# A change to a kernel

A Trainium2 kernel in raw Bass. Each change is traced through the code before it is run; then its result is given, and at the end why.

## The inputs

From the reference program:

~~~python
D_MODEL = 1024
BATCH = 1
SEQ = 512
DEPTH = 2
HEAD_DIM = 64
D_MIX = D_MODEL
RWKV_HEADS = (3 * D_MIX) // (8 * HEAD_DIM)
D_RWKV = RWKV_HEADS * HEAD_DIM
ATTN_HEADS = (3 * D_MIX) // (8 * HEAD_DIM)
D_ATTN = ATTN_HEADS * HEAD_DIM
D_CONV = D_MIX - D_RWKV - D_ATTN
DECAY_LORA = 32
ICLR_LORA = 32
GATE_LORA = 64
CONV_WIDTH = 31
DILATED_PATTERNS = ((128, 1), (512, 4), (2048, 16))
ATTN_BLOCK = 128
D_FF = 2816
NORM_EPS = 1e-6
RWKV_GN_EPS = 64e-5
CONV_LN_EPS = 1e-5
D_SHIFT = 3 * D_RWKV + DECAY_LORA + ICLR_LORA + GATE_LORA
D_IN = D_SHIFT + 3 * D_ATTN + 2 * D_CONV
N_A = DEPTH // 2
N_B = DEPTH - N_A
MEM_LEN = 256
MEM_HEADS = 4
MEM_DH = D_MODEL // (2 * MEM_HEADS)
MEM_WIDTH = MEM_HEADS * MEM_DH
GLA_HEADS = 4
GLA_DV = D_MODEL // (2 * GLA_HEADS)
GLA_DK = GLA_DV // 2
GLA_QK = GLA_HEADS * GLA_DK
GLA_V = GLA_HEADS * GLA_DV
GLA_RANK = 16
GLA_TAU = 16.0
GLA_CHUNK = 64
NSA_HEADS = 8
NSA_GROUPS = 2
NSA_HPG = NSA_HEADS // NSA_GROUPS
CMP_BLOCK = 32
EPS = 1e-6
def setup_inputs(seed=0):
    out = dict(first_inputs(seed))
    for name, value in second_inputs(seed + 1).items():
        if name != "x":
            out[name + "_2"] = value
    return out
def setup_inputs(seed=0):
    import zlib
    import numpy as np
    out = dict(_drawn_inputs(seed))
    spreads = {}
    factors = {'rwkv_w2': 3.643,
     'rwkv_ln_b': 5.383,
     'attn_q_norm': 4.761,
     'attn_k_norm': 4.672,
     'conv_dw_b': 2.773,
     'conv_ln_b': 5.671,
     'g_mix_2': 4.487,
     'g_ffn_2': 3.788,
     'g_mem_2': 8.0,
     'conv_b_2': 8.0,
     'a_b_alpha_2': 8.0,
     'a_g_head_2': 8.0,
     'g_kv_2': 8.0,
     'pe_k_2': 8.0,
     'pe_v_2': 34.752,
     'g_final_2': 7.939}
    for name, (base, spread) in spreads.items():
        noise = np.random.default_rng([zlib.crc32(name.encode()), seed]).standard_normal(out[name].shape)
        drawn = base * np.exp(spread * noise) if base else spread * noise
        out[name] = __import__('jax').numpy.asarray(drawn.astype(out[name].dtype))
    for name, factor in factors.items():
        out[name] = (out[name] * factor).astype(out[name].dtype)
    return out
~~~

## The kernel

This version passes the check below. Parts that the changes do not touch are left out, as marked.

~~~python
import math
from contextlib import ExitStack, contextmanager
from dataclasses import dataclass
from typing import Any
import numpy as np
import concourse.bass as bass
from concourse import mybir
F32 = mybir.dt.float32
F32R = mybir.dt.float32r
ALU = mybir.AluOpType
ACT = mybir.ActivationFunctionType
AX = mybir.AxisListType
P = 128
D = 1024
T = 512
NT = T // P
KD = D // P
FF = 2816
KF = FF // P
# ... lines 20 to 25 left out
CV = 2
TAPS = 31
# ... lines 28 to 31 left out
NORMED_FIRST = 12
# ... lines 33 to 36 left out
HALF = T // 2
QUARTER = KD // 2 * P
SHIFTED = 10
NGC = T // GC
NCMP = 31
NEG = -1e30
def columns(widths):
    at, out = 0, {}
# ... lines 45 to 85 left out
class Phases:
# ... lines 87 to 90 left out
    def phase(self, *names):
        nc = self.nc
        own = self.FIRST + self.SIZE * (self.n % 2)
# ... lines 94 to 96 left out
        with ExitStack() as ctx:
            sems = [ctx.enter_context(nc.semaphore(f"{n}_{self.n}", num=own + i)) for i, n in enumerate(names)]
            block = ctx.enter_context(nc.Block())
# ... lines 100 to 102 left out
            yield (block, *sems)
@dataclass
class Product:
# ... lines 106 to 127 left out
    def place(self, i):
        return i if self.order is None else self.order[i]
    def paired_next(self):
        return self.kind == "residual" and self.next_gain is not None and self.next.kind == "gated"
# ... lines 132 to 138 stand in the diff
    def makes_beside(self, i):
        if self.kind != "projected" or self.next is None or self.next.gain is None:
# ... lines 141 to 152 stand in the diff
    return out
def residual(weights, source, factor, next_gain):
    return Product("residual", weights, KD, source, factor=factor, next_gain=next_gain)
def projected(weights, m, source, dst, n=T, gain=None, same_norm=False, beside=(), order=None, heads=False, decays=False, arranges=False):
    return Product("projected", weights, m, source, n=n, dst=dst, gain=gain, same_norm=same_norm, beside=beside, order=order, heads=heads, decays=decays, arranges=arranges)
class Core:
    SLOTS = 3
    SLOT = 4 * QUARTER
# ... lines 161 to 167 left out
    AT_TEMPS = AT_SMALL + SMALL
    N_TEMPS = max(align(NCB), 8 * T + 8)
    AT_WORK = AT_TEMPS + N_TEMPS
# ... lines 171 to 178 stand in the diff
    AT_BIG = AT_WORK + 53 * T
    AT_MIX = AT_BIG + align(M_IN * (T + 1))
    def __init__(self, nc, ctx, dram):
        self.nc, self.dram, self.phases, self.chains = nc, dram, Phases(nc), 0
        base = -(-nc.sbuf_base // 32) * 32
        at = lambda name, shape, offset, dt=F32: nc.alloc_sbuf_tensor_at(name, shape, dt, offset=base + 4 * offset)
# ... lines 185 to 192 left out
        self.masks = at("masks", [P, NCB], self.AT_TEMPS)
        self.tile_raw = at("raw_tiles", [P, self.SLOTS, self.SLOT], self.AT_WORK)
        self.tile_lo = at("tile_lo", [P, self.SLOTS, self.SLOT], self.AT_WORK, F32R)
# ... lines 196 to 204 stand in the diff
        self.hid_lo = at("hid_lo", [P, KF // 2, T], self.AT_HID + KF // 2 * T, F32R)
        self.turn_raw = at("turn_raw", [P, KD // 2, 4 * HALF], self.AT_TURN + 4 * (KD // 2) * HALF)
        self.open_squared = at("open_squared", [P, KD, T], self.AT_HID)
        self.fresh = at("fresh", [P, KD, T], self.AT_SUM_HI)
# ... lines 209 to 219 left out
        (self.par2_landed, self.consts_landed, self.par1_landed, self.half_landed, self.half_hi, self.half_split,
         self.cleared) = (ctx.enter_context(nc.semaphore(name, num=222 + KD + k)) for k, name in enumerate(opening))
        self.slot_sems = [[ctx.enter_context(nc.semaphore(f"raw_slot{r}_{s}", num=100 + 4 * s + r)) for r in range(4)] for s in range(2)]
# ... lines 223 to 245 left out
        at = j + first
# ... lines 247 to 251 left out
    def chain(self, products, source, gain=None, at_start=(), prefetched=0):
        nc, banks, R = self.nc, self.banks, self.SLOTS
        landed = self.slot_sems[self.chains % 2]
# ... lines 255 to 258 left out
        if source == "x":
            turns, fed, summed_sets = KD // 2, KD, 1
        for k, p in enumerate(products):
# ... lines 262 to 283 left out
            if p.kind == "gated":
                pairs += p.m
                tapped += 3 * p.m + 1 if p.taps is not None else 0
            beside += len(p.beside)
            p.beside_landed = 16 * beside
            frees += len(p.blocked) if p.kind == "gated" else p.m
        units = [(p, i) for p in products for i in range(p.m)]
        last = len(units) - 1
        is_pair = lambda u: 0 <= u <= last and units[u][0].kind == "gated"
# ... lines 293 to 299 stand in the diff
            if p.kind == "gated":
                self.multiplied_before.append(multiplied_so_far)
                multiplied_so_far += 6 if in_blocks(u) else 1
            frees += in_blocks(u) or not is_pair(u)
            self.frees.append(frees)
        bank_read = lambda u: (own["prod_ready"], units[u][0].pairs + units[u][1] + 1) if is_pair(u) and not in_blocks(u) else (bank_free, self.frees[u])
        names = ("unit_done", "multiplied", "hi_ready", "tile_split", "bank_free", "added_up", "sum_hi_ready", "sum_split", "kept", "read_out", "up_made",
# ... lines 307 to 310 left out
        with self.phases.phase(*names) as (block, *sems):
# ... lines 312 to 316 left out
            nth = lambda u: self.nth_blocked[units[u][0].pairs + units[u][1]]
            @block.sync
            def _(sp):
# ... lines 320 to 323 left out
                for u, (p, i) in enumerate(units):
                    name, at, kc = p.weights
                    if u >= prefetched:
                        if u >= R:
                            sp.wait_ge(unit_done, u - R + 1)
                        n = self.SLOT if p.kind == "gated" else kc * P
                        sp.dma_start(self.tile_raw[:, u % R, 0:n], self.weight_part(name, at, p.stride * i)).then_inc(landed[u % R], 16)
# ... lines 331 to 350 left out
            def _(pe):
# ... lines 352 to 364 left out
                def tile(u, p, i):
                    hi, lo = self.sources(p.source)
                    ready = own["hid_ready"] if p.source == "hid" else src_ready
                    bank = banks[u % 2][:, 0:p.n]
# ... lines 369 to 377 left out
                    mm.then_inc(unit_done, 1)
                    if i == 0 and p.normed:
                        sum_of_squares(p)
                def straight_pair(u, p, i):
                    up_bank, gate_bank = self.whole_banks(u)
                    one = lambda at, block, j: at[:, block * QUARTER + j * P:block * QUARTER + (j + 1) * P]
                    opens = source == "x" and u == 0
                    if opens:
                        pe.wait_ge(self.half_split, 1)
                    for bank, blocks in ((gate_bank, (0, 1)), (up_bank, (3, 2))):
                        if not (opens and blocks[0] == 0):
                            pe.wait_ge(tile_split, u + 1)
                        for c in range(KD):
# ... lines 391 to 395 left out
                            nc.tensor.matmul(bank, wh, self.src_lo[:, c, :], start=False, stop=False)
                            mm = nc.tensor.matmul(bank, wl, self.src_hi[:, c, :], start=False, stop=(c == KD - 1))
                        mm.then_inc(multiplied if blocks[0] == 0 else unit_done, 1)
                        if blocks[0] == 0 and p.normed and i == (1 if u < 2 and source == "x" else 0):
                            sum_of_squares(p)
                def pair(u, p, i):
                    s, before = self.nth_blocked[p.pairs + i], self.multiplied_before[p.pairs + i]
                    half = lambda at, k: at[:, k * HALF:(k + 1) * HALF]
# ... lines 404 to 410 stand in the diff
                        for j in range(KD // 2):
                            (wh, wl), (hi, lo) = weights(block, j), by(j)
                            nc.tensor.matmul(bank, wh, hi, start=start and j == 0, stop=False, skip_group_check=True)
                            nc.tensor.matmul(bank, wh, lo, start=False, stop=False, skip_group_check=True)
                            mm = nc.tensor.matmul(bank, wl, hi, start=False, stop=(j == KD // 2 - 1), skip_group_check=True)
# ... lines 416 to 434 stand in the diff
                        pe.wait_ge(*bank_read(u - 2))
                    if p.in_blocks(i):
                        pair(u, p, i)
# ... lines 438 to 446 left out
            @block.scalar
            def _(act):
                def split_hi(u):
                    act.wait_ge(landed[u % R], 16 * (u // R + 1))
# ... lines 451 to 461 stand in the diff
                    act.wait_ge(self.consts_landed, 16)
                    nc.scalar.activation(rstd, banks[7][:, 0:p.n], ACT.Ln, bias=self.c("eps6"), scale=1.0 / D).then_inc(logged, 1)
                    act.wait_ge(logged, p.rstds)
                    nc.scalar.activation(rstd, rstd, ACT.Exp, scale=-0.5).then_inc(rstd_ready, 1)
                if source == "x":
                    self.open_activations(act, own, landed[0])
                else:
                    for k in range(KD):
                        nc.scalar.activation(self.hid_hi[:, k, :], self.mix[:, k, :], ACT.Copy).then_inc(src_hi_ready, 1)
                        if k == 0:
                            split_hi(0)
                for u, (p, i) in enumerate(units):
                    if u < last and not (source == "x" and u == 1):
                        split_hi(u + 1)
                    if p.in_blocks(i):
# ... lines 477 to 489 stand in the diff
                    if source == "x" and u < 4:
                        self.turns_hi(act, own, p, i)
                    if source == "x" and u == 0:
                        split_hi(2)
                    if i == 0 and p.normed:
# ... lines 495 to 508 left out
            @block.vector
            def _(dve):
                v = nc.vector
                def split_lo(u):
                    dve.wait_ge(hi_ready, u + 1)
                    if in_blocks(u):
# ... lines 515 to 526 stand in the diff
                    for k in range(KD):
                        dve.wait_ge(src_hi_ready, k + 1)
                        v.tensor_tensor(self.hid_lo[:, k, :], self.mix[:, k, :], self.hid_hi[:, k, :].bitcast(F32), ALU.subtract).then_inc(src_ready, 1)
                        if k == 0:
                            split_lo(0)
# ... lines 532 to 561 stand in the diff
                        dve.wait_ge(unit_done, u + 1)
                        v.tensor_tensor(p.dst[:, p.place(i), 0:p.n], banks[u % 2][:, 0:p.n], self.rstd_of(p), ALU.mult).then_inc(bank_free, 1)
                    made = p.makes_beside(i)
                    for c in made:
# ... lines 566 to 605 left out
    def norm_heads(self, dve, own, p, i):
        n = i - 4 - NORMED_FIRST
        if 0 <= n < self.HEAD_CHUNKS and n % 2:
            for m in (n - 1, n):
                one = self.pj(p.place(NORMED_FIRST + m))
# ... lines 611 to 614 left out
    def shift_tokens(self, pool, own, p):
        g, shifted = self.nc.gpsimd, own["shifted"]
        step = self.units("ring", 4, 1)[:, 0, :]
        pool.wait_ge(own["bank_free"], p.tiles + 1)
        g.memset(self.proj[:, :, 0:1], 0.0).then_inc(shifted, 1)
        for n in range(SHIFTED):
# ... lines 621 to 623 left out
            g.tensor_tensor(step, self.proj[:, c, 0:T], self.pj(c), ALU.subtract).then_inc(shifted, 1)
# ... lines 625 to 630 left out
    def prepared_memory(self, cc):
        one = lambda mem, i: self.units(mem, i, 1)[:, 0, :]
# ... lines 633 to 694 left out
    def prepare_vectors(self, dve, own, p, i):
        v, prepared = self.nc.vector, own["prepared"]
        ends = self.small[:, 0:RW * NCH].rearrange("p (c n) -> p c n", c=RW)
        for cc, first in enumerate(PREPARED_AT):
# ... lines 699 to 728 left out
            if i == first + 5:
# ... lines 730 to 734 left out
                v.scalar_tensor_tensor(val, sums[1][:, :], -1.0 / HD, val, ALU.mult, ALU.add).then_inc(prepared, 1)
# ... lines 736 to 753 left out
    def make_fresh(self, dve, own, p, c):
        one, fresh = self.make_source(p)
# ... lines 756 to 759 left out
        self.nc.vector.tensor_scalar(fresh[:, c % 2, :], one[:, c, :], p.gain[:, c:c + 1], None, ALU.mult).then_inc(own["made_fresh"], 1)
    def make_hi(self, act, own, p, c):
        one, fresh = self.make_source(p)
        hi, _ = self.sources(p.source)
        act.wait_ge(own["made_fresh"], p.made + c + 1)
        self.nc.scalar.activation(hi[:, c, :], fresh[:, c % 2, :], ACT.Copy).then_inc(own["made_hi"], 1)
# ... lines 766 to 769 left out
    def make_lo(self, dve, own, p, c):
        v = self.nc.vector
        one, fresh = self.make_source(p)
        hi, lo = self.sources(p.source)
        dve.wait_ge(own["made_hi"], p.made + c + 1)
        v.tensor_tensor(lo[:, c, :], fresh[:, c % 2, :], hi[:, c, :].bitcast(F32), ALU.subtract).then_inc(own["src_ready"], 1)
        if p.source == "mem":
            total = self.mem_temps[:, 3, :]
            dve.wait_ge(own["made_squared"], c + 1)
            if c == 0:
                v.tensor_copy(total, self.mem_temps[:, 2, :]).then_inc(own["made_sum"], 1)
            else:
                dve.wait_ge(own["made_sum"], c)
                v.tensor_tensor(total, total, self.mem_temps[:, 2, :], ALU.add).then_inc(own["made_sum"], 1)
    def pair_banks(self, u):
        first, carried, single = (self.banks[n] for n in ((1, 4, 5) if u % 2 else (0, 2, 3)))
        return first[:, 0:HALF], carried[:, 0:HALF], (single[:, 0:HALF], single[:, HALF:T])
# ... lines 787 to 812 stand in the diff
        prod = self.temps[:, 4 + n % 2, :]
        return prod[:, 0:HALF], prod[:, HALF:T]
    def keep_carried(self, act, own, u, p, i):
        n = p.pairs + i
        s, before = self.nth_blocked[n], self.multiplied_before[n]
        if n >= 2:
            act.wait_ge(own["hid_ready"], n - 1)
        act.wait_ge(own["multiplied"], before + 1)
        self.nc.scalar.activation(self.kept_halves(n)[1], self.pair_banks(u)[1], ACT.Copy).then_inc(own["kept"], 1)
    def keep_first(self, act, own, u, p, i):
# ... lines 823 to 835 stand in the diff
        tile = self.weight_part(name, at, 0)
        chunk = lambda k: sp.dma_start(self.x[:, k, :], dram["x"][:, k, :]).then_inc(self.x_landed[k], 16)
        sp.dma_start(self.par2[:, :], dram["par2"]).then_inc(self.par2_landed, 16)
        sp.dma_start(self.tile_raw[:, 0, 0:half], tile[:, 0:half]).then_inc(self.half_landed, 16)
        for k in range(4):
            chunk(k)
        sp.dma_start(self.tile_raw[:, 0, half:2 * half], tile[:, half:2 * half]).then_inc(landed, 16)
# ... lines 843 to 849 left out
    def open_sum(self, dve, own):
        v = self.nc.vector
        dve.wait_ge(own["x_squared"], 2)
        v.tensor_tensor(self.squares, self.open_squared[:, 0, :], self.open_squared[:, 1, :], ALU.add).then_inc(own["sum_done"], 1)
        for k in range(2, KD):
            dve.wait_ge(own["x_squared"], k + 1)
            dve.wait_ge(own["sum_done"], k - 1)
            v.tensor_tensor(self.squares, self.squares, self.open_squared[:, k, :], ALU.add).then_inc(own["sum_done"], 1)
        dve.wait_ge(self.consts_landed, 16)
        dve.wait_ge(self.par1_landed, 16)
    def open_activations(self, act, own, landed):
        nc, half = self.nc, self.SLOT // 2
# ... lines 862 to 864 left out
        nc.scalar.activation(self.tile_hi[:, 0, 0:half], self.tile_raw[:, 0, 0:half], ACT.Copy).then_inc(self.half_hi, 1)
        for k in range(KD):
            act.wait_ge(own["next_ready"], k + 1)
            nc.scalar.activation(self.src_hi[:, k, :], self.fresh[:, k, :], ACT.Copy).then_inc(own["next_hi"], 1)
            if k == 4:
                act.wait_ge(landed, 16)
                nc.scalar.activation(self.tile_hi[:, 0, half:2 * half], self.tile_raw[:, 0, half:2 * half], ACT.Copy).then_inc(own["hi_ready"], 1)
            if k >= KD // 2:
                self.open_square(act, own, k - KD // 2)
    def open_source(self, dve, own, gain):
        v, half = self.nc.vector, self.SLOT // 2
# ... lines 876 to 878 left out
        for k in range(KD + 1):
# ... lines 880 to 882 left out
            if k:
                dve.wait_ge(own["next_hi"], k)
                v.tensor_tensor(self.src_lo[:, k - 1, :], self.fresh[:, k - 1, :], self.src_hi[:, k - 1, :].bitcast(F32), ALU.subtract).then_inc(own["src_ready"], 1)
            if k == 0:
                dve.wait_ge(self.half_hi, 1)
                split(slice(0, half)).then_inc(self.half_split, 1)
            if k == 5:
                dve.wait_ge(own["hi_ready"], 1)
                split(slice(half, 2 * half)).then_inc(own["tile_split"], 1)
    def turns_hi(self, act, own, p, i):
        for j in p.turned_at(i):
            act.wait_ge(own["turned"], p.turns + j + 1)
            self.nc.scalar.activation(self.turn_hi[:, j, :], self.turn_raw[:, j, :], ACT.Copy).then_inc(own["turn_hi_ready"], 1)
    def make_turns(self, dve, own, p, i):
        v, step = self.nc.vector, own["turn_step"]
        half = lambda at, k: at[:, k * HALF:(k + 1) * HALF]
        dve.wait_ge(own["next_ready"], p.fresh + KD)
        for j in p.turned_at(i):
            early, late, raw, n = self.fresh[:, j, :], self.fresh[:, KD // 2 + j, :], self.turn_raw[:, j, :], p.turns + j
# ... lines 902 to 906 left out
            v.tensor_tensor(half(raw, 2), half(late, 0), half(raw, 0), ALU.subtract).then_inc(own["turned"], 1)
# ... lines 908 to 922 left out
    def add_residual(self, dve, own, p, i, u, between):
        v, bank, levelled = self.nc.vector, self.banks[u % 2], self.temps[:, 6, :]
        one, squared = self.x[:, i, :], self.temps[:, 3, :]
        dve.wait_ge(own["unit_done"], u + 1)
        if p.by_rstd:
            if p.added + i:
                dve.wait_ge(own["x_added"], p.added + i)
            v.tensor_tensor(levelled, bank[:, :], self.temps[:, 2, :], ALU.mult).then_inc(own["bank_free"], 1)
            dve.wait_ge(own["bank_free"], self.frees[u])
            v.scalar_tensor_tensor(one, levelled, float(p.factor), one, ALU.mult, ALU.add).then_inc(own["x_added"], 1)
        else:
            v.scalar_tensor_tensor(one, bank[:, :], float(p.factor), one, ALU.mult, ALU.add).then_inc(own["bank_free"], 1)
        if p.next_gain is not None:
            dve.wait_ge(*self.x_ready(own, p, i, u))
            fresh = self.fresh_of(p, i)
            v.tensor_scalar(fresh, one, p.next_gain[:, i:i + 1], None, ALU.mult).then_inc(own["next_ready"], 1)
            dve.wait_ge(own["next_hi"], p.fed + i + 1)
            v.tensor_tensor(self.src_lo[:, i, :], fresh, self.src_hi[:, i, :].bitcast(F32), ALU.subtract).then_inc(own["src_ready"], 1)
        between()
        if p.squared:
            dve.wait_ge(own["x_squared"], p.squares_before + i + 1)
            if i == 0:
                v.tensor_copy(self.squares, squared).then_inc(own["sum_done"], 1)
            else:
                dve.wait_ge(own["sum_done"], p.sums + i)
                v.tensor_tensor(self.squares, self.squares, squared, ALU.add).then_inc(own["sum_done"], 1)
    def open_gate(self, act, own, p, i):
        n = p.pairs + i
        one = self.temps[:, n % 2, :]
# ... lines 952 to 961 left out
        self.nc.vector.tensor_tensor(self.temps[:, n % 2, 0:HALF], self.pair_banks(u)[2][0], self.kept_halves(n)[0], ALU.add).then_inc(own["read_out"], 1)
# ... lines 963 to 967 left out
        self.nc.vector.tensor_tensor(gate[:, HALF:T], self.pair_banks(u)[0], self.kept_halves(n)[0], ALU.add).then_inc(own["read_out"], 1)
# ... lines 969 to 973 left out
    def level_gate(self, dve, own, p, i, source):
        v, n, at, rstd = self.nc.vector, p.pairs + i, p.offset + i, self.rstd_of(p)
        gate, raw, taps_done = self.temps[:, n % 2, :], self.gate_room[:, n % 2, :], own["taps_done"]
# ... lines 977 to 1021 left out
    def attention_pairs(self, pairs, scale, values=(), finish=False, ahead=None):
        nc, banks = self.nc, self.banks
        units = [(c, i, b) for c, pair in enumerate(pairs) for i in reversed(range(NT)) for b in range(len(pair["sets"]))]
        n, nb = len(units), len(pairs[0]["sets"])
        SE = self.units("arena", 22, 8).rearrange("p (s e) t -> p s e t", e=2)
# ... lines 1027 to 1038 left out
        with self.phases.phase(*names) as (block, *sems):
# ... lines 1040 to 1104 left out
            def _(act):
# ... lines 1106 to 1110 left out
                for s in range(n + 3):
                    if s < n:
                        for e in range(2):
                            act.wait_ge(biased, 2 * s + e + 1)
                            one = SE[:, s % 4, e, 0:keys[s]]
# ... lines 1116 to 1130 left out
            def _(pool):
                for u in range(n):
                    c, i, b = units[u]
                    pool.wait_ge(inverted, (2 if pairs[c].get("gates") is not None else 1) * (u + 1))
                    one = SE[:, u % 4, 0, 0:keys[u]]
                    nc.gpsimd.tensor_scalar(one, one, rec[:, 2 * u:2 * u + 1], None, ALU.mult).then_inc(normed_p, 1)
            @block.vector
            def _(dve):
# ... lines 1139 to 1145 left out
                def invert(u):
# ... lines 1147 to 1155 left out
                    one = SE[:, u % 4, 1, 0:keys[u]]
# ... lines 1157 to 1193 left out
    def p1(self, name, at=0, n=1):
# ... lines 1195 to 1202 left out
    def rwkv_chunks(self):
# ... lines 1204 to 1231 left out
        taps = [(j, c) for j in reversed(range(TAPS)) for c in range(CV)]
        names = ("multiplied", "kept_v", "kept_a", "stepped_0", "stepped_1", "added_0", "added_1", "ends_scaled", "term_ready", "added",
                 "y_ready", "squared", "var_sum")
        with self.phases.phase(*names) as (block, multiplied, kept_v, kept_a, stepped_0, stepped_1, added_0, added_1, ends_scaled, term_ready, added,
# ... lines 1236 to 1241 left out
            def _(pe):
                behind = None
                def half(at, lhs, rhs, e, c):
# ... lines 1245 to 1248 left out
                def product(name, cc, lhs, rhs, skip=0):
                    nonlocal behind
                    at = (name, cc)
                    if at in ring and ring.index(at) >= 5:
                        last = ring[ring.index(at) - 5]
# ... lines 1254 to 1271 left out
                def step(e, c):
# ... lines 1273 to 1460 left out
    def dilated_attention(self, ahead):
        vt = self.units("arena", 15, 3).rearrange("p u t -> p (u t)").rearrange("p (n f) -> p n f", f=AT * P)
        bias = self.units("arena", 6, 6)
        pairs = []
# ... lines 1465 to 1478 left out
    def load_ahead(self, sp, name, first, kc, n):
        landed = self.slot_sems[self.chains % 2]
        for j in range(n):
            sp.dma_start(self.tile_raw[:, j, 0:kc * P], self.weight_part(name, first, j)).then_inc(landed[j], 16)
    def finish_sums(self, pe, own, s):
        nc, bank = self.nc, self.banks[7]
# ... lines 1485 to 1521 left out
    def finish_vectors(self, dve, own, s):
# ... lines 1523 to 1526 left out
        if s == 1:
            dve.wait_ge(own["conv_mean"], 1)
            for c in range(CV):
                v.scalar_tensor_tensor(acc[:, c, :], self.banks[7][:, :], -1.0 / (CV * P), acc[:, c, :], ALU.mult, ALU.add).then_inc(own["conv_centred"], 1)
        if s in (5, 6, 7):
# ... lines 1532 to 1536 left out
            v.scalar_tensor_tensor(y[:, cc, :], y[:, cc, :], self.p1("ln_b", cc), bonus, ALU.add, ALU.add).then_inc(y_scaled, 1)
# ... lines 1538 to 1544 left out
    def conv_terms(self, act, taps, first, n, term_ready, added):
        z, acc, slots = self.conv_memory()
        for k in range(first, min(first + n, len(taps))):
# ... lines 1548 to 1554 left out
            else:
                self.nc.scalar.activation(slots[k % 4][:, 0:T - late], z[:, c, 0:T - late], ACT.Copy, scale=w).then_inc(term_ready, 1)
    def conv_sums(self, pool, taps, term_ready, added):
        _, acc, slots = self.conv_memory()
        for k, (j, c) in enumerate(taps):
# ... lines 1560 to 1563 left out
            else:
                if k >= CV:
                    pool.wait_ge(added, k - CV + 1)
                self.nc.gpsimd.tensor_tensor(acc[:, c, late:], acc[:, c, late:], slots[k % 4][:, 0:T - late], ALU.add).then_inc(added, 1)
    def first_mixers(self, layer):
        self.rwkv_chunks()
        self.dilated_attention(ahead=("w_out", layer * KD, KD, 2))
    def layer_products(self, layer):
# ... lines 1572 to 1578 stand in the diff
    def p2(self, name, at=0, n=1):
        a = PC2[name] + at
        return self.par2[:, a:a + n]
    def memory_products(self, layer):
        at = 19 * (T + 1)
# ... lines 1584 to 1587 left out
    def memory_attention(self, first, done, gla=False, nsa=False, ahead=None):
        nc, banks, scale = self.nc, self.banks, P ** -0.5
        n = 4 * NT
        SE, ET = (self.units(mem, at, 2).rearrange("p u t -> p (u t)").rearrange("p (s t) -> p s t", t=MEM_T)
# ... lines 1592 to 1596 left out
        with self.phases.phase(*names) as (block, *sems):
            own = dict(zip(names, sems))
            (scored, biased, exped, inverted, weighted, turned, copied_a, copied_v, weighed, out_done, values_turned, values_copied) = sems[0:12]
# ... lines 1600 to 1656 left out
            def _(act):
                for s in range(n + 5):
# ... lines 1659 to 1661 left out
                    if s < n:
                        act.wait_ge(biased, s + 1)
                        one = SE[:, s % 4, :]
# ... lines 1665 to 1765 left out
    def gla_units(self):
        flat = lambda w, f: self.units(*w).rearrange("p u t -> p (u t)").rearrange("p (n f) -> p n f", f=f)
        S = self.units("arena", 20, 8).rearrange("p u t -> p (u t)").rearrange("p (c n f) -> p c n f", c=2, f=P)
# ... lines 1769 to 1772 left out
        at = (2 * (c // 4 % 2) + cc) * P
# ... lines 1774 to 1776 left out
        Kh, Vt, S, A = self.gla_units()
# ... lines 1778 to 1832 left out
    def gla_activations(self, act, own, s, n):
# ... lines 1834 to 1837 left out
        if s == 0:
            act.wait_ge(own["kt_turned"], 1)
            nc.scalar.activation(Kh[:, :, 0:P], by_tile(banks[4]), ACT.Copy).then_inc(own["kt_copied_a"], 1)
        if s == 1:
            for h in (0, 2):
                act.wait_ge(own["v_turned"], h + 1)
                nc.scalar.activation(Vt[:, :, h * P:(h + 1) * P], by_tile(banks[4 + h]), ACT.Copy).then_inc(own["v_copied_a"], 1)
# ... lines 1845 to 1856 left out
    def gla_vectors(self, dve, own, s):
        v, banks = self.nc.vector, self.banks
        Kh, Vt, S, A = self.gla_units()
# ... lines 1860 to 1869 left out
        if s in (3, 4, 6, 7):
            first = 4 * (s - 3 - s // 5)
            for c in range(first, min(first + 4, NGC - 1)):
                dve.wait_ge(own["kv_product"], 1 + c // 8)
                for cc in range(2):
# ... lines 1875 to 1877 left out
                    else:
                        dve.wait_ge(own["scanned"], 2 * c + cc - 1)
                        v.scalar_tensor_tensor(S[:, cc, c + 1, :], S[:, cc, c, :], ends[:, cc, c:c + 1], kv, ALU.mult, ALU.add).then_inc(own["scanned"], 1)
# ... lines 1881 to 1889 left out
        if s in (14, 15):
            for h in (2 * s - 28, 2 * s - 27):
                dve.wait_ge(own["stored"], h + 1)
                v.scalar_tensor_tensor(self.mix[:, h, :], o[:, h, :], self.p2("g_head"), self.pj(8 + h), ALU.mult, ALU.mult).then_inc(own["opened"], 1)
# ... lines 1894 to 1896 left out
                dve.wait_ge(own["opened"], h + 1)
                v.tensor_tensor(self.mix[:, h, :], self.mix[:, h, :], rs[:, h, :], ALU.mult)
    def gla_layer(self):
# ... lines 1900 to 1906 stand in the diff
        kv = self.big[:, at:at + 6 * T].rearrange("p (n t) -> p n t", t=T)
        w1_k, w1_v = by_token(self.mix), by_token(self.units("ring", 0, 8))
        w2 = self.units("ring", 8, 1)[:, 0, 0:2 * P].rearrange("p (n f) -> p n f", f=P)
# ... lines 1910 to 1929 left out
    def blocks_memory(self, n):
        at = 10 * (T + 1) + 6 * T
        z = (self.ring[:, 9 * T:9 * T + 32 * NCMP] if n else self.big[:, at:at + 32 * NCMP]).rearrange("p (j g b) -> p j g b", g=2, b=NCMP)
        steps = [self.units("arena", 12 + 2 * i + n, 1)[0:2 * NCMP, 0, 0:256] for i in range(5)]
# ... lines 1934 to 1947 left out
        for half in range(2):
# ... lines 1949 to 1951 left out
    def nsa_sums(self, pe, own, s):
# ... lines 1953 to 1994 left out
        if s in (16, 17):
            S = self.weights_memory()[1]
# ... lines 1997 to 2001 left out
    def nsa_activations(self, act, own, s):
# ... lines 2003 to 2011 left out
        if s in (13, 14):
            S = self.weights_memory()[1]
            half = S[:, 2 * (s - 13):2 * (s - 12)].rearrange("p c i e w -> p (c i e) w")
# ... lines 2015 to 2020 left out
    def nsa_vectors(self, dve, own, s):
        v, banks, chain, cmp_chain, W = self.nc.vector, self.banks, own["chain"], own["cmp_chain"], GC
        bias, S, top, den, rec = self.weights_memory()
# ... lines 2024 to 2061 left out
                v.tensor_copy(out_k[r, w], banks[4][r, 0:NCMP]).then_inc(own["kept"], 1)
                v.tensor_copy(out_v[w, r], banks[5][0:NCMP, r]).then_inc(own["kept"], 1)
# ... lines 2064 to 2074 left out
        if s in (14, 15):
            g = s - 14
            steps = 6 + g * (3 + 2 * NT)
# ... lines 2078 to 2090 left out
    def nsa_layer(self):
# ... lines 2092 to 2097 left out
        pairs = []
# ... lines 2099 to 2132 left out
def build(nc, dram, parts=3):
    with ExitStack() as ctx:
        core = Core(nc, ctx, dram)
        p2 = lambda name, layer: core.p2(name, layer * KD, KD)
        core.chain(core.layer_products(0), source="x", gain=p2("norm_ffn1", 0), prefetched=1)
# ... lines 2138 to 2188 left out
        "down1": tiles_of(i["ffn1_w_down"], KF // 2),
        "w_in": tiles_of(i["w_in"], KD).reshape(2, M_IN, P, KD * P)[:, W_IN_ORDER].reshape(-1, P, KD * P),
# ... lines 2191 to 2195 left out
        "down3": tiles_of(i["w_down_2"], KF // 2),
# ... lines 2197 to 2218 left out
~~~

## The check

Each version is built for the chip and then run in the instruction-level simulator with its race detector on. The run must end, and the outputs must be finite and agree with the reference within bounds. A version can fail by a data race, a semaphore race, a deadlock, NaN or inf, wrong values, a read of memory that it has not written, or a refusal by the build. The simulator fills memory that was never written with NaN and refuses most reads of bytes that still belong to an earlier tile.

## Change 1, to the kernel above

~~~diff
--- before.py
+++ after.py
@@ -132,7 +132,7 @@
     def turned_at(self, i):
         if self.kind != "gated" or not self.normed:
             return ()
-        step = 1 if self.blocked == SLOW_BLOCKED else 2
+        step = 1 if self.blocked[0] > KD // 2 else 2
         return tuple(range(step * i, min(step * (i + 1), KD // 2)))
     def in_blocks(self, i):
         return self.kind == "gated" and i in self.blocked
@@ -141,12 +141,17 @@
             return ()
         first = 0 if self.next.source == "x" else 2
         return tuple(range(2 * (i - first), 2 * (i - first) + 2)) if first <= i < first + KD // 2 else ()
-EARLY_BLOCKED, SLOW_BLOCKED, LATE_BLOCKED = (3, 5, 7, 9), (5, 7, 9), (0, 2, 4, 6, 8, 10)
-def feed_forward(up, down, layer, factor, next_gain, taps=None, tap_bias=None, slow=False):
+EARLY_BLOCKED, OPEN_BLOCKED, LATE_BLOCKED = (3, 4, 6, 7, 9, 10), (5, 6, 8, 9), (0, 1, 3, 4, 6, 7, 9, 10)
+CONV_EARLY_BLOCKED, CONV_LATE_BLOCKED = (5, 7, 9), (0, 2, 4, 6, 8, 10)
+RING = 5
+def feed_forward(up, down, layer, factor, next_gain, taps=None, tap_bias=None, opens=False):
     half = KF // 2
     out = []
     for part in range(2):
-        blocked = LATE_BLOCKED if part else SLOW_BLOCKED if slow else EARLY_BLOCKED
+        if taps is not None:
+            blocked = CONV_LATE_BLOCKED if part else CONV_EARLY_BLOCKED
+        else:
+            blocked = LATE_BLOCKED if part else OPEN_BLOCKED if opens else EARLY_BLOCKED
         out.append(Product("gated", (up, layer * KF + part * half, KD), half, "x", same_norm=part == 1, blocked=blocked, offset=part * half, taps=taps, tap_bias=tap_bias))
         out.append(Product("residual", (down, layer * 2 * KD + part, half), KD, "hid", stride=2, factor=factor, by_rstd=True,
                            next_gain=next_gain if part else None, squared=part == 1))
@@ -171,8 +176,8 @@
     AT_HI = AT_WORK + SLOTS * SLOT
     AT_SRC = AT_HI + 2 * SLOT
     AT_SUM_HI = AT_SRC + 2 * KD * T
-    AT_SUM = AT_SUM_HI + SLOT
-    AT_HID = AT_SUM + SLOT
+    AT_SUM = AT_SUM_HI + RING * QUARTER
+    AT_HID = AT_SUM + RING * QUARTER
     AT_TURN = AT_HID + KF * T
     AT_END = AT_TURN + 2 * 4 * (KD // 2) * HALF
     AT_MEM = AT_WORK + 38 * T + T
@@ -196,9 +201,9 @@
         self.tile_hi = at("tile_hi", [P, 2, self.SLOT], self.AT_HI, F32R)
         self.src_hi = at("src_hi", [P, KD, T], self.AT_SRC, F32R)
         self.src_lo = at("src_lo", [P, KD, T], self.AT_SRC + KD * T, F32R)
-        self.sum_raw = at("sum_raw", [P, self.SLOT], self.AT_SUM)
-        self.sum_lo = at("sum_lo", [P, self.SLOT], self.AT_SUM, F32R)
-        self.sum_hi = at("sum_hi", [P, self.SLOT], self.AT_SUM_HI, F32R)
+        self.sum_raw = at("sum_raw", [P, RING, QUARTER], self.AT_SUM)
+        self.sum_lo = at("sum_lo", [P, RING, QUARTER], self.AT_SUM, F32R)
+        self.sum_hi = at("sum_hi", [P, RING, QUARTER], self.AT_SUM_HI, F32R)
         self.turn_hi = at("turn_hi", [P, KD // 2, 4 * HALF], self.AT_TURN, F32R)
         self.turn_lo = at("turn_lo", [P, KD // 2, 4 * HALF], self.AT_TURN + 4 * (KD // 2) * HALF, F32R)
         self.hid_hi = at("hid_hi", [P, KF // 2, T], self.AT_HID, F32R)
@@ -293,7 +298,6 @@
         in_blocks = lambda u: 0 <= u <= last and units[u][0].in_blocks(units[u][1])
         self.nth_blocked = {n: k for k, n in enumerate(p.pairs + i for p, i in units if p.in_blocks(i))}
         self.unit_blocked = [u for u in range(last + 1) if in_blocks(u)]
-        assert not any(in_blocks(u) and in_blocks(u + 1) for u in range(last))
         self.multiplied_before, self.frees = [], []
         multiplied_so_far = frees = 0
         for u, (p, i) in enumerate(units):
@@ -404,7 +408,7 @@
                     first_bank, carried, single = self.pair_banks(u)
                     one = lambda at, block, j: at[:, block * QUARTER + j * P:block * QUARTER + (j + 1) * P]
                     straight = lambda block, j: (one(self.tile_hi[:, u % 2, :], block, j), one(self.tile_lo[:, u % R, :], block, j))
-                    combined = lambda block, j: (one(self.sum_hi, block, j), one(self.sum_lo, block, j))
+                    combined = lambda block, j: (self.sum_place(self.sum_hi, s, block)[:, j * P:(j + 1) * P], self.sum_place(self.sum_lo, s, block)[:, j * P:(j + 1) * P])
                     source = lambda c, k: (half(self.src_hi[:, c, :], k), half(self.src_lo[:, c, :], k))
                     turn = lambda j, k: (half(self.turn_hi[:, j, :], k), half(self.turn_lo[:, j, :], k))
                     def product(bank, weights, block, by, start):
@@ -416,19 +420,21 @@
                         return mm
                     if i == p.blocked[0]:
                         pe.wait_ge(own["turn_ready"], p.turns + KD // 2)
-                    pe.wait_ge(sum_split, 2 * s + 1)
+                    pe.wait_ge(sum_split, 4 * s + 1)
                     product(carried, combined, 0, lambda j: turn(j, 3), True).then_inc(multiplied, 1)
                     pe.wait_ge(tile_split, u + 1)
                     product(first_bank, straight, 0, lambda j: source(j, 0), True).then_inc(multiplied, 1)
                     product(single[0], straight, 1, lambda j: source(4 + j, 0), True).then_inc(multiplied, 1)
                     pe.wait_ge(kept, 4 * s + 1)
+                    pe.wait_ge(sum_split, 4 * s + 2)
                     product(carried, combined, 1, lambda j: source(4 + j, 1), False).then_inc(multiplied, 1)
-                    pe.wait_ge(sum_split, 2 * s + 2)
+                    pe.wait_ge(sum_split, 4 * s + 3)
                     pe.wait_ge(kept, 4 * s + 2)
                     product(first_bank, combined, 2, lambda j: turn(j, 0), False).then_inc(multiplied, 1)
                     pe.wait_ge(read_out, 2 * s + 1)
                     product(single[1], straight, 2, lambda j: turn(j, 2), True).then_inc(multiplied, 1)
                     pe.wait_ge(read_out, 2 * s + 2)
+                    pe.wait_ge(sum_split, 4 * s + 4)
                     product(first_bank, combined, 3, lambda j: turn(j, 1), False).then_inc(unit_done, 1)
                 for u, (p, i) in enumerate(units):
                     if u >= 2:
@@ -451,11 +457,9 @@
                     if u >= 2:
                         act.wait_ge(unit_done, u - 1)
                     nc.scalar.activation(self.tile_hi[:, u % 2, 0:width(u)], self.tile_raw[:, u % R, 0:width(u)], ACT.Copy).then_inc(hi_ready, 1)
-                def split_sums_hi(u):
-                    for half in range(2):
-                        act.wait_ge(added_up, 4 * nth(u) + 3 + half)
-                        at = slice(2 * half * QUARTER, 2 * (half + 1) * QUARTER)
-                        nc.scalar.activation(self.sum_hi[:, at], self.sum_raw[:, at], ACT.Copy).then_inc(sum_hi_ready, 1)
+                def split_sum_hi(u, k):
+                    act.wait_ge(added_up, 4 * nth(u) + (1, 3, 2, 4)[k])
+                    nc.scalar.activation(self.sum_place(self.sum_hi, nth(u), k), self.sum_place(self.sum_raw, nth(u), k), ACT.Copy).then_inc(sum_hi_ready, 1)
                 def rstd_now(p):
                     rstd = self.rstd_of(p)
                     act.wait_ge(summed, p.rstds)
@@ -477,13 +481,22 @@
                         self.keep_carried(act, own, u, p, i)
                         if is_pair(u - 1):
                             self.hidden_hi(act, own, *units[u - 1])
+                        if in_blocks(u + 1):
+                            split_sum_hi(u + 1, 0)
                         self.keep_first(act, own, u, p, i)
-                        self.keep_late(act, own, u, p, i)
+                        self.keep_late(act, own, u, p, i, 0)
+                        if in_blocks(u + 1):
+                            split_sum_hi(u + 1, 1)
+                            split_sum_hi(u + 1, 2)
+                        self.keep_late(act, own, u, p, i, 1)
+                        if in_blocks(u + 1):
+                            split_sum_hi(u + 1, 3)
                     else:
                         if is_pair(u - 1):
                             self.hidden_hi(act, own, *units[u - 1])
                         if in_blocks(u + 1):
-                            split_sums_hi(u + 1)
+                            for k in range(4):
+                                split_sum_hi(u + 1, k)
                     if source == "x" and u == 0:
                         for k in range(KD // 2, KD):
                             self.open_square(act, own, k)
@@ -515,12 +528,14 @@
                         dve.wait_ge(added_up, 4 * (nth(u) + 1))
                     v.tensor_tensor(self.tile_lo[:, u % R, 0:width(u)], self.tile_raw[:, u % R, 0:width(u)],
                                     self.tile_hi[:, u % 2, 0:width(u)].bitcast(F32), ALU.subtract).then_inc(tile_split, 1)
-                def split_sums_lo(u, half):
-                    if in_blocks(u):
-                        at = slice(2 * half * QUARTER, 2 * (half + 1) * QUARTER)
-                        dve.wait_ge(sum_hi_ready, 2 * nth(u) + half + 1)
-                        v.tensor_tensor(self.sum_lo[:, at], self.sum_raw[:, at], self.sum_hi[:, at].bitcast(F32),
-                                        ALU.subtract).then_inc(sum_split, 1)
+                def split_sums_lo(u, ks):
+                    for k in ks if in_blocks(u) else ():
+                        lo, raw, hi = (self.sum_place(at, nth(u), k) for at in (self.sum_lo, self.sum_raw, self.sum_hi))
+                        dve.wait_ge(sum_hi_ready, 4 * nth(u) + k + 1)
+                        v.tensor_tensor(lo, raw, hi.bitcast(F32), ALU.subtract).then_inc(sum_split, 1)
+                def add_weights(u, steps):
+                    for k in steps if in_blocks(u) else ():
+                        self.add_weight(dve, own, landed[u % R], u, *units[u], k)
                 if source == "x":
                     self.open_source(dve, own, gain)
                 else:
@@ -532,30 +547,37 @@
                 for u, (p, i) in enumerate(units):
                     if is_pair(u - 1):
                         self.multiply_gate(dve, own, u - 1, *units[u - 1])
-                    if in_blocks(u + 1):
-                        self.add_weights(dve, own, landed[(u + 1) % R], u + 1, *units[u + 1])
-                    if u < last and not (source == "x" and u == 1):
+                    joined = in_blocks(u) and in_blocks(u + 1)
+                    add_weights(u + 1, (0,) if joined else range(4))
+                    if u < last and not joined and not (source == "x" and u == 1):
                         split_lo(u + 1)
                     if source == "x" and u == 0:
                         self.open_sum(dve, own)
                     if is_pair(u - 1):
                         self.hidden_lo(dve, own, *units[u - 1])
                     if p.in_blocks(i):
+                        if joined:
+                            split_sums_lo(u + 1, (0,))
                         self.first_half(dve, own, u, p, i)
+                        if joined:
+                            add_weights(u + 1, (1, 2))
                         self.scale_gate(dve, own, u, p, i)
+                        if joined:
+                            add_weights(u + 1, (3,))
+                            split_lo(u + 1)
+                            split_sums_lo(u + 1, (1, 2, 3))
                         continue
                     if p.kind == "gated":
                         if p.turned_at(i):
                             self.make_turns(dve, own, p, i)
                         if source == "x" and u == 0:
                             split_lo(2)
-                        split_sums_lo(u + 1, 0)
-                        split_sums_lo(u + 1, 1)
+                        split_sums_lo(u + 1, range(4))
                         self.scale_straight(dve, own, u, p, i)
                         continue
-                    split_sums_lo(u + 1, 0)
+                    split_sums_lo(u + 1, (0, 1))
                     if p.kind == "residual":
-                        self.add_residual(dve, own, p, i, u, lambda u=u: split_sums_lo(u + 1, 1))
+                        self.add_residual(dve, own, p, i, u, lambda u=u: split_sums_lo(u + 1, (2, 3)))
                     else:
                         if i == 0:
                             dve.wait_ge(rstd_ready, p.rstds)
@@ -787,26 +809,31 @@
     def whole_banks(self, u):
         up, gate = (1, 5) if u % 2 else (0, 3)
         return self.banks[up][:, :], self.banks[gate][:, :]
-    def add_weights(self, dve, own, landed, u, p, i):
-        v, s, R = self.nc.vector, self.nth_blocked[p.pairs + i], self.SLOTS
-        added_up = own["added_up"]
+    def sum_place(self, at, s, k):
+        return at[:, (4 * s + k) % RING, :]
+    def add_weight(self, dve, own, landed, u, p, i, step):
+        v, s, R, added_up = self.nc.vector, self.nth_blocked[p.pairs + i], self.SLOTS, own["added_up"]
         raw = lambda block: self.tile_raw[:, u % R, block * QUARTER:(block + 1) * QUARTER]
-        total = lambda block: self.sum_raw[:, block * QUARTER:(block + 1) * QUARTER]
-        dve.wait_ge(landed, 16 * (u // R + 1))
-        if p.normed and i == p.blocked[0]:
-            dve.wait_ge(own["turned"], p.turns + KD // 2)
-        if s:
-            dve.wait_ge(own["multiplied"], self.before_blocked(s - 1) + 1)
-        v.tensor_tensor(total(0), raw(3), raw(2), ALU.add).then_inc(added_up, 1)
-        if s:
-            dve.wait_ge(own["multiplied"], self.before_blocked(s - 1) + 5)
-        dve.wait_ge(added_up, 4 * s + 1)
-        v.tensor_tensor(total(2), total(0), raw(0), ALU.subtract).then_inc(added_up, 1)
-        dve.wait_ge(added_up, 4 * s + 2)
-        v.tensor_tensor(total(1), raw(1), total(2), ALU.subtract).then_inc(added_up, 1)
-        if s:
-            dve.wait_ge(own["unit_done"], self.unit_blocked[s - 1] + 1)
-        v.tensor_tensor(total(3), raw(0), raw(3), ALU.subtract).then_inc(added_up, 1)
+        total = lambda k: self.sum_place(self.sum_raw, s, k)
+        if step == 0:
+            dve.wait_ge(landed, 16 * (u // R + 1))
+            if p.normed and i == p.blocked[0]:
+                dve.wait_ge(own["turned"], p.turns + KD // 2)
+            if s >= 2:
+                dve.wait_ge(own["unit_done"], self.unit_blocked[s - 2] + 1)
+            v.tensor_tensor(total(0), raw(3), raw(2), ALU.add).then_inc(added_up, 1)
+        if step == 1:
+            if s:
+                dve.wait_ge(own["multiplied"], self.before_blocked(s - 1) + 4)
+            dve.wait_ge(added_up, 4 * s + 1)
+            v.tensor_tensor(total(2), total(0), raw(0), ALU.subtract).then_inc(added_up, 1)
+        if step == 2:
+            dve.wait_ge(added_up, 4 * s + 2)
+            v.tensor_tensor(total(1), raw(1), total(2), ALU.subtract).then_inc(added_up, 1)
+        if step == 3:
+            if s:
+                dve.wait_ge(own["multiplied"], self.before_blocked(s - 1) + 5)
+            v.tensor_tensor(total(3), raw(0), raw(3), ALU.subtract).then_inc(added_up, 1)
     def before_blocked(self, s):
         return self.multiplied_before[{k: n for n, k in self.nth_blocked.items()}[s]]
     def kept_halves(self, n):
@@ -823,13 +850,12 @@
         n = p.pairs + i
         act.wait_ge(own["multiplied"], self.multiplied_before[n] + 2)
         self.nc.scalar.activation(self.kept_halves(n)[0], self.pair_banks(u)[0], ACT.Copy).then_inc(own["kept"], 1)
-    def keep_late(self, act, own, u, p, i):
+    def keep_late(self, act, own, u, p, i, k):
         n = p.pairs + i
         _, carried, single = self.pair_banks(u)
-        for k, bank in enumerate((carried, single[1])):
-            act.wait_ge(own["multiplied"], self.multiplied_before[n] + 4 + 2 * k)
-            act.wait_ge(own["read_out"], 2 * self.nth_blocked[n] + 1 + k)
-            self.nc.scalar.activation(self.kept_halves(n)[0], bank, ACT.Copy).then_inc(own["kept"], 1)
+        act.wait_ge(own["multiplied"], self.multiplied_before[n] + 4 + 2 * k)
+        act.wait_ge(own["read_out"], 2 * self.nth_blocked[n] + 1 + k)
+        self.nc.scalar.activation(self.kept_halves(n)[0], (carried, single[1])[k], ACT.Copy).then_inc(own["kept"], 1)
     def open_loads(self, sp, p, landed):
         dram, half = self.dram, self.SLOT // 2
         name, at, _ = p.weights
@@ -1572,7 +1598,7 @@
         gains = lambda n: self.p2(n, layer * KD, KD)
         w_in = projected(("w_in", layer * M_IN, KD), M_IN, "x", self.proj[:, :, 1:T + 1], beside=self.masks_load(),
                          order=W_IN_ORDER, heads=True)
-        return *feed_forward("gu1", "down1", layer, 0.5, gains("norm_mix"), slow=layer == 0), w_in
+        return *feed_forward("gu1", "down1", layer, 0.5, gains("norm_mix"), opens=layer == 0), w_in
     def layer_end(self, layer, next_gain):
         w_out = residual(("w_out", layer * KD, KD), "mix", 1.0, self.p2("norm_ffn2", layer * KD, KD))
         return w_out, *feed_forward("gu2", "down2", layer, 0.5, next_gain)
@@ -1900,7 +1926,7 @@
         self.memory_attention(12, [self.mix[:, 4 + c, :] for c in range(4)], gla=True, ahead=("a_out", 0, KD, 2))
     def conv_ffn(self, layer, next_gain):
         taps = [self.p2("cw", (3 * layer + j) * KF, KF) for j in range(3)]
-        return feed_forward("gu3", "down3", layer, 1.0, next_gain, taps, self.p2("cb", layer * KF, KF), slow=True)
+        return feed_forward("gu3", "down3", layer, 1.0, next_gain, taps, self.p2("cb", layer * KF, KF))
     def nsa_places(self):
         by_token = lambda u: u.rearrange("p u t -> p (u t)").rearrange("p (j f) -> p j f", f=256)
         at = 10 * (T + 1)
~~~

### Trace

1. The diff, in order:
 - `turned_at`: the step test becomes `self.blocked[0] > KD // 2`.
 - Blocked tuples: adjacent blocked units now exist; `RING = 5`; `slow` becomes `opens`.
 - Layout: `AT_SUM` and `AT_HID` move by `RING * QUARTER` instead of `SLOT`. `sum_raw`, `sum_lo` and `sum_hi` become `[P, RING, QUARTER]`.
 - The assert against adjacent blocked units goes.
 - PE `pair`: combined weights come from `sum_place`; `sum_split` now counts 4 per unit.
 - ACT: `split_sum_hi(u, k)` works per quarter; `keep_late` takes `k`.
 - DVE: `split_sums_lo(u, ks)`, `add_weights(u, steps)` and a `joined` path interleaved with `first_half` and `scale_gate`.
 - `add_weight` has steps 0 to 3 with new waits. Callers are renamed.

2. `turned_at`. `KD // 2` is 4. `OPEN_BLOCKED` and `CONV_EARLY_BLOCKED` start at 5, so the step is 1 and turns fall at i = 0..3. `EARLY_BLOCKED` starts at 3, so the step is 2 and turns fall at i = 0, 1. Part 1 has `same_norm=True`; whether `normed` is then false depends on a line left out, as in the passing version. All turns precede the first blocked unit.

3. Space. `QUARTER` is 512 and `SLOT` 2048, so one quarter more in each of two buffers adds 1024 floats, 4 KiB per partition. The total depends on lines left out, including `AT_WORK` constants and the end of the layout. No printed line puts it over the limit, so no finding rests on it.

4. Do ring places get reused too early? Block k of blocked unit s sits at `(4 * s + k) % 5`, so its predecessor is global quarter 4s+k-5.
 - k=0: 4(s-2)+3, block 3 of s-2, read by the last product. Step 0 waits `unit_done` of `unit_blocked[s - 2]`.
 - k=1: 4(s-1)+0, read by product 1. Step 2 follows step 1's wait for `before + 4`.
 - k=2: 4(s-1)+1, read by product 4. Step 1 waits `before + 4`.
 - k=3: 4(s-1)+2, read by product 5. Step 3 waits `before + 5`.
 For s=1, places are 4,0,1,2; for s=2 they are 3,4,0,1. The reuse between units is covered, and `sum_hi` inherits it through `added_up`.

5. Do the counts agree? Steps write totals 0, 2, 1, 3, so `added_up` reaches 4s+1, +2, +3, +4. `split_sum_hi` waits on `(1, 3, 2, 4)[k]`, which matches. `sum_hi_ready` rises in k order 0..3, and lo waits on `4 * nth(u) + k + 1`. PE waits `sum_split` 4s+1 before block 0, +2 before block 1, +3 before block 2, +4 before block 3. All four match.

6. Can the joined path lock up? With u=5 and u+1=6, ACT takes hi 0 after `keep_carried`, and DVE has already issued step 0. ACT then does `keep_first` and `keep_late` 0, which needs `read_out` 2s+1 from `first_half`. Hi 1 and 2 need step 1 and step 2, whose only PE wait is product 4 of unit 5. Product 4 needs `kept` 4s+1 and unit 5's own `sum_split`. Step 3 needs product 5, which needs `kept` 4s+2. Both are reachable, and the printed lines show no cycle.

7. What does the joined DVE order do to the bytes of total(0)? The buffers are `sum_raw = at(..., self.AT_SUM)` and `sum_lo = at(..., self.AT_SUM, F32R)`, the same address. For u=5 in the opening chain (blocked 5, 6), unit 5 has s=0 and unit 6 has s=1. DVE issues:
 - `add_weights(u + 1, (0,))`: total(0) = raw(3)+raw(2) into place 4, `added_up` to 5.
 - `split_sums_lo(u + 1, (0,))`: lo(0) = sum_raw(0) - sum_hi(0), written over place 4, `sum_split` to 5.
 - `first_half` of unit 5.
 - `add_weights(u + 1, (1, 2))`: step 1 computes `v.tensor_tensor(total(2), total(0), raw(0), ALU.subtract)`, reading place 4.
 Place 4 now holds the small remainder of the sum. Formerly all four sums were complete before the first half was split. Thus total(2) becomes lo(0)-raw(0), and total(1) = raw(1)-total(2) inherits the error. Unit 6's products would use wrong weights.

8. Is that read at least ordered after the lo write? Step 1 waits for `multiplied` at before(0)+4 and `added_up` at 5. The latter is raised by step 0, before the lo write. Product 4 of unit 5 waits on `tile_split`, `kept` 1 and `sum_split` 1 and 2, all of unit 5; none is the fifth `sum_split` increment. The printed line of the first gate half adds `single[0]` and kept half 0, which ACT supplies by `keep_first`; ACT had waited only for `added_up` 5 through `split_sum_hi(u + 1, 0)`. The waits of `first_half` are left out, but its operands call for nothing beyond that. No wait on `sum_split` from DVE is printed anywhere.

9. Does the shared engine order the pair? The Trainium skill's VectorE page says the DRAIN does not make a same-engine read after write safe, though it also reports that one intervening op removed the staleness on silicon. The kernel's own chains still carry a semaphore past an intervening operation: `conv_sums` waits `added` at `k - CV + 1` with CV=2, and the GLA scan waits `scanned` at `2 * c + cc - 1`. That matches a checker which asks for a wait on the writer. The lo write and the step 1 read of place 4 have none.

10. Other places. `split_lo(u + 1)` in the joined path follows step 3 and waits `added_up` 4*(nth+1), so raw tile blocks survive until they have been summed. Bank use by adjacent units alternates by parity in `pair_banks`, with `bank_read(u - 2)` guarding reuse. In the non-joined paths all four steps precede every lo split, so they stay sound.

11. Weighing. Joined units occur in the opening feed-forward (5,6 and 8,9 in its first part) and in the later non-convolution ones. The value error of step 7 is certain on every schedule. The same access is unordered by any semaphore, and the race detector would meet it in the first chain, before outputs are compared. The forecast is a data race on the first joined unit's sum quarter, with wrong values as the runner-up should same-engine order be accepted.

Verdict before the run: it fails with a data race (chance of passing: 3 in 100).

### Result

The version failed with a data race.

~~~text
RaceCondition: Single-core race (core 0)
READ(sum_raw_61) without proper synchronization with prior op WRITE(sum_lo_62) which is DVE instruction #76, but this READ is only synchronized with DVE instructions through #74.
Prior Instruction I-4051 : DVE TensorTensor wait:S[sum_hi_ready_1]>=5 out=[dt.float32r@sum_lo_62_set+2048:[[2560, 128], [1, 512]]] in=[dt.float32@sum_raw_61_set+2048:[[2560, 128], [1, 512]], dt.float32@sum_hi_63_set+2048:[[2560, 128], [1, 512]]] op=AluOpType.subtract  update:S[sum_split_1]++1
Current Instruction I-4057 : DVE TensorTensor wait:S[added_up_1]>=5 out=[dt.float32@sum_raw_61_set+512:[[2560, 128], [1, 512]]] in=[dt.float32@sum_raw_61_set+2048:[[2560, 128], [1, 512]], dt.float32@raw_tiles_56_set:[[6144, 128], [1, 512]]] op=AluOpType.subtract  update:S[added_up_1]++1
~~~

## Trying a fix

Steps 7 and 8 found it: I-4051 writes `sum_lo` at +2048, place 4, and I-4057 reads `sum_raw` there, synchronized only through #74 though the write is #76. The remainder must be written after step 1's read; step 2's `added_up` wait already orders that.

~~~diff
--- before.py
+++ after.py
@@ -557,9 +557,8 @@
                         self.hidden_lo(dve, own, *units[u - 1])
                     if p.in_blocks(i):
-                        if joined:
-                            split_sums_lo(u + 1, (0,))
                         self.first_half(dve, own, u, p, i)
                         if joined:
                             add_weights(u + 1, (1, 2))
+                            split_sums_lo(u + 1, (0,))
                         self.scale_gate(dve, own, u, p, i)
                         if joined:
~~~

Step 2 waits for the `added_up` count raised by step 1, so the remainder written after it cannot spoil total(0). `sum_split` still rises in block order, and the next unit's first product waits for it only after all products of the current unit, so no cycle arises. The risk left is a second fault in lines left out, such as the gate functions or bank release under adjacent blocked units; a pass is likely. Chance of passing: 84 in 100.

The patched version passed the check.

The run confirms the new order of the joined path in the simulator; the patched version was not run on a chip. The patch cures the fault: step 1 reads total(0) while it is still the sum. It gives up issuing the low split of block 0 ahead of `first_half`, and keeps the adjacent blocked units and the ring. The paths that are not joined need no such mend, since their four steps come before the low splits.

## Why change 1 failed

Rule, from the race message: a read after a write on DVE, though both are on the same engine, needs a wait or an explicit drain that covers the writer. Before the change, `split_sums_hi` waited for `added_up` 4 * nth(u) + 3 before block 0 could be split, so step 1 had read total(0) by then.

A chip would be harmed too (not run): DVE's queue is strict FIFO, so the split is issued first; `first_half`, taken to hold the printed gate line that adds `single[0]` (its heading is left out), puts at least one DVE op between the two, which by the Trainium skill's VectorE page removed the staleness, so the step 1 input would be the remainder, giving wrong sums for unit 6 by the code.

The trace in hindsight. The forecast was right. Step 7 decided it, and step 8 showed that the waits of step 1 do not cover the lo write; both hold. The places in step 4 agree with `(4 * s + k) % 5` on recounting. Steps 2 and 3 rested partly on left-out lines, and step 8 inferred the waits of `first_half`; the message settles that last doubt, since it finds no wait that covers the writer. In step 7, the words that all four sums were complete before the split hold for the low part; the high part of the first half waited for three. The run stopped at the race, so the wrong values of steps 7 and 11 are read from the code and were not seen. The pass of the patched version supports steps 4 to 6 on ring reuse, counts and the absence of a lock, in the simulator.

To carry over. When a change moves a split that writes its low part in place over a sum ahead of other work, check that every reader of the raw sum comes before that write, even on the same engine. A wait that covers the writer would end the race but leave such a reader with the low part.
